# A change to a kernel

A Trainium2 kernel in Tile for eight cores. Each change is traced through the code before it is run; then its result is given, and at the end why.

## The inputs

From the reference program:

~~~python
D_MODEL = 1024
BATCH = 1
SEQ = 512
DEPTH = 1
D_RNN = D_MODEL
RNN_BLOCKS = 8
RNN_BLOCK_W = D_RNN // RNN_BLOCKS
CONV_RNN = 4
RG_LRU_C = 8.0
DIFF_HEADS = 4
DIFF_HEAD_DIM = 64
DIFF_QK = DIFF_HEADS * 2 * DIFF_HEAD_DIM
DIFF_WIDTH = DIFF_HEADS * 2 * DIFF_HEAD_DIM
FOX_HEADS = 8
FOX_HEAD_DIM = 64
FOX_WIDTH = FOX_HEADS * FOX_HEAD_DIM
N_BUCKETS = 32
MAX_EXACT = N_BUCKETS // 2
MAX_DISTANCE = 128
Q_BLOCK = 128
D_FF = ((8 * D_MODEL // 3 + 127) // 128) * 128
CONV_FFN = 3
N_BRANCH = 3
EPS = 1e-6
IN_WIDTHS = (D_RNN, D_RNN, DIFF_QK, DIFF_QK, DIFF_WIDTH, FOX_WIDTH, FOX_WIDTH, FOX_WIDTH, FOX_HEADS, N_BRANCH * D_MODEL)
N_IN = int(sum(IN_WIDTHS))
IN_SPLITS = tuple(int(v) for v in np.cumsum(IN_WIDTHS)[:-1])
kernel_name = "hybrid_rglru_diffattn_fox_gated_trunk"
~~~

The reference program's inputs, by name, type and shape, before any split over the cores:

~~~text
x: bfloat16 [1, 512, 1024]
norm1_g: bfloat16 [1, 1024]
w_in: bfloat16 [1, 1024, 8200]
rnn_conv_w: bfloat16 [1, 4, 1024]
rnn_conv_b: bfloat16 [1, 1024]
rg_w_r: bfloat16 [1, 8, 128, 128]
rg_b_r: bfloat16 [1, 1024]
rg_w_i: bfloat16 [1, 8, 128, 128]
rg_b_i: bfloat16 [1, 1024]
rg_a: bfloat16 [1, 1024]
diff_lq1: bfloat16 [1, 64]
diff_lk1: bfloat16 [1, 64]
diff_lq2: bfloat16 [1, 64]
diff_lk2: bfloat16 [1, 64]
diff_subln_g: bfloat16 [1, 128]
rel_bias: bfloat16 [32, 4]
fox_b_f: bfloat16 [1, 8]
gate_b: bfloat16 [1, 3, 1024]
w_br_rnn: bfloat16 [1, 1024, 1024]
w_br_diff: bfloat16 [1, 512, 1024]
w_br_fox: bfloat16 [1, 512, 1024]
w_out: bfloat16 [1, 1024, 1024]
norm2_g: bfloat16 [1, 1024]
ffn_up: bfloat16 [1, 1024, 5632]
ffn_conv_w: bfloat16 [1, 3, 5632]
ffn_conv_b: bfloat16 [1, 5632]
ffn_down: bfloat16 [1, 2816, 1024]
final_g: bfloat16 [1024]
~~~

## The kernel

This version passes the check below. Parts that the changes do not touch are left out, as marked.

~~~python
import math
import numpy as np
import ml_dtypes
import concourse.bass as bass
import concourse.tile as tile
from concourse import mybir
BF = mybir.dt.bfloat16
F32 = mybir.dt.float32
HF = mybir.dt.float16
A = mybir.AluOpType
AF = mybir.ActivationFunctionType
AX = mybir.AxisListType
C8 = ("core_a", "core_b", "hbm")
NEG = -1.0e30
LNEXP = "natural_log_exp_and_others"
TANHEXP = "exp_and_others"
def input_shard_spec():
    return {
        "rnn_conv_w": (None, None, C8),
        "rnn_conv_b": (None, C8),
        "rg_w_r": (None, C8, None, None),
        "rg_b_r": (None, C8),
# ... lines 23 to 27 left out
        "gate_b": (None, None, C8),
        "norm2_g": (None, C8),
        "final_g": (C8,),
        "w_br_rnn": (None, None, C8),
        "w_br_diff": (None, None, C8),
# ... lines 33 to 36 left out
def _bucket(n):
    if n < 16:
        return n
    v = 16 + int(np.float32(np.log(np.float32(n) / np.float32(16.0))) / np.float32(math.log(8.0)) * np.float32(16.0))
    return min(v, 31)
def _consts():
    i = np.arange(128)
# ... lines 44 to 56 left out
def kernel(tc, ins, outs):
    nc = tc.nc
    out = outs[0]
    ins = {k: v[tuple(slice(None) for _ in v.shape)] for k, v in ins.items()}
    pack, oh = _consts()
    pack_d = nc.inline_tensor(pack, name="cpack")
    oh_d = nc.inline_tensor(oh, name="coh")
    u_d = nc.dram_tensor("u_scratch", [1, 768], BF)
    NH = 2
    W = 512 // NH
    TH = 4 // NH
    LAM0 = 0.8 - 0.6 * math.exp(0.0)
    ROWS = [(0, 128), (128, 128), (256, 96)]
    with tc.sbuf_pool(name="const", bufs=1) as cp, tc.sbuf_pool(name="wts", bufs=1) as wp, \
# ... lines 71 to 73 left out
        x_t = [ap_.tile([128, 1024], BF, name=f"x_t{t}", tag=f"row{t}") for t in range(4)]
        xs = ins["x"][0].rearrange("(t p) c -> p t c", p=128)
        cpk = cp.tile([128, 4, 128], BF, name="cpk")
        mhalf = cp.tile([128, 8], F32, name="mhalf")
        nc.vector.memset(mhalf[:], -0.5)
        for t in (0, 1):
            nc.sync.dma_start(out=x_t[t][:], in_=xs[:, t, :])
        nc.scalar.dma_start(out=cpk[:, 0, :], in_=pack_d[:, 0:128])
        nc.scalar.preload_act_table_set(LNEXP)
        pid = nc.partition_id()
        w_in = ins["w_in"][0]
        def wslice(dst, src, off, n):
            nc.sync.dma_start(out=dst, in_=src[:, bass.ds(off, n)].rearrange("(k p) c -> p k c", p=128))
        w_v = wp.tile([128, 8, 193], BF, name="w_v")
        w_xr = wp.tile([128, 8, 128], BF, name="w_xr", tag="w_xr")
        wslice(w_v[:, :, 192:193], w_in, pid + 5120, 1)
        wslice(w_v[:, :, 0:128], w_in, (pid // 2) * 128 + 3072, 128)
        wslice(w_v[:, :, 128:192], w_in, pid * 64 + 4608, 64)
        for t in (3, 2):
            nc.sync.dma_start(out=x_t[t][:], in_=xs[:, t, :])
        wslice(w_xr[:], w_in, pid * 128, 128)
        bf_c = cp.tile([128, 1], BF, name="bf_c")
        nc.sync.dma_start(out=bf_c[:], in_=ins["fox_b_f"].to_broadcast([128, 1]))
        relc = cp.tile([33, 1], BF, name="relc")
        nc.vector.memset(relc[32:33, :], NEG)
        nc.sync.dma_start(out=relc[0:32, :], in_=ins["rel_bias"])
        oh_sb = cp.tile([33, 768], BF, name="oh_sb")
        nc.sync.dma_start(out=oh_sb[:], in_=oh_d[:, :])
        NP = 12
        prow = cp.tile([NP, 128], BF, name="prow")
        g1row = cp.tile([8, 128], BF, name="g1row")
        nc.gpsimd.dma_start(out=g1row[:], in_=ins["norm1_g"][0].rearrange("(a b) -> a b", b=128))
        nc.gpsimd.dma_start(out=prow[0:1, :], in_=ins["rg_a"])
        nc.gpsimd.dma_start(out=prow[1:5, :], in_=ins["rnn_conv_w"][0])
        nc.gpsimd.dma_start(out=prow[5:6, :], in_=ins["rnn_conv_b"])
        nc.gpsimd.dma_start(out=prow[6:7, :], in_=ins["rg_b_r"])
        nc.gpsimd.dma_start(out=prow[7:8, :], in_=ins["rg_b_i"])
        nc.gpsimd.dma_start(out=prow[8:11, :], in_=ins["gate_b"][0])
        nc.gpsimd.dma_start(out=prow[11:12, :], in_=ins["diff_subln_g"])
        BUFS = {"mm": 2, "s": 2, "t": 2, "o": 2}
        def psum(tag, shape=(128, 512), dt=F32):
            return pp.tile(list(shape), dt, name=tag, tag=tag, bufs=BUFS[tag])
        def mm_ps(shape=(128, 512)):
            return psum("mm", shape)
        yr_all = [rp.tile([128, 8, 256], HF, name=f"yr_all{c}") for c in range(2)]
        yd_all = [rp.tile([128, 8, 128], HF, name=f"yd_all{c}") for c in range(2)]
        yf_all = [rp.tile([64, 8, 256], HF, name=f"yf_all{c}") for c in range(2)]
        m_all = [rp.tile([128, 8, W], BF, name=f"m_all{c}") for c in range(NH)]
        x1_all = [rp.tile([128, 8, W], BF, name=f"x1_all{c}") for c in range(NH)]
        ss_all = [rp.tile([128, 8, TH], F32, name=f"ss_all{c}") for c in range(NH)]
        h_all = [[rp.tile([ROWS[j][1], 8, W], BF, name=f"h_all{c}_{j}") for j in range(3)] for c in range(NH)]
        x2_all = [rp.tile([128, 8, 128], BF, name=f"x2_all{t}") for t in range(4)]
        ss3_all = [rp.tile([128, 8, 1], F32, name=f"ss3_all{t}") for t in range(4)]
        shared = [*yr_all, *yd_all, *yf_all, *m_all, *x1_all, *ss_all, *[t for l in h_all for t in l], *x2_all, *ss3_all]
        with tc.collective(replica_groups=[list(range(8))], shared_outs=[t[:] for t in shared], sems=NH * 9 + 8) as cc:
            sem_i = [0]
            def ag(dst, src, pat="R p f -> S p R f"):
                k = sem_i[0]
                sem_i[0] += 1
                inc = cc.remote_dma_broadcast_einops(dst, src, remote_sem=cc.sems[k], repeat=pat)
                cc.wait_inc(cc.sems[k], inc, acquire=[dst])
            ident, anti, maskn, tri = (cpk[:, i, :] for i in range(4))
            def wtile(name, n=128, tag=None):
                return wp.tile([128, 8, n], BF, name=name, tag=tag or name)
            ident16 = cp.tile([128, 128], HF, name="ident16")
            onesb = cp.tile([128, 128], BF, name="onesb")
            nc.vector.memset(onesb[:], 1.0)
            wz = ap_.tile([128, 512], BF, name="wz", tag="kT")
            nc.vector.memset(wz[:], 0.0)
            ccol = ap_.tile([128, 4, 128], HF, name="ccol")
            nc.vector.memset(ccol[:], 0.0)
            qz = [ap_.tile([128, 256], HF, name=f"qz{c}") for c in range(2)]
            for c in range(2):
                nc.vector.memset(qz[c][:], 0.0)
            xp = ap_.tile([128, 515], HF, name="xp")
            nc.vector.memset(xp[:, 0:3], 0.0)
            qaug = ap_.tile([128, 512], HF, name="qaug")
            kaug = ap_.tile([128, 512], HF, name="kaug")
            nc.vector.memset(qaug[:], 0.0)
            for i in range(3):
                wps = psum("o", (128, 512))
                nc.tensor.matmul(wps[:], lhsT=onesb[:], rhs=wz[:], start=True, stop=True)
            ss = ap_.tile([128, 4], F32, name="ss")
            rstd = ap_.tile([128, 4], F32, name="rstd")
            diag = ap_.tile([128, 4, 128], HF, name="diag")
            hT = [ap_.tile([128, 2, 512], HF, name=f"hT{i}", tag=f"hT{i}") for i in range(4)]
            rb = ap_.tile([128, 512], HF, name="rb")
            ssb = ap_.tile([128, 4], F32, name="ssb")
            junk = [ap_.tile([128, 1024], BF, name="junk", tag=f"a{k}") for k in ("v", "2")]
            def stat(t):
                nc.scalar.activation(junk[0][:, 0:512], x_t[t][:, 0:512], AF.Square, scale=1.0 / 32, accum_out=ss[:, t:t + 1])
                nc.vector.scalar_tensor_tensor(junk[1][:, 0:512], x_t[t][:, 512:1024], 1.0 / 1024, x_t[t][:, 512:1024], A.mult, A.mult, accum_out=ssb[:, t:t + 1])
            def rstd1(h):
                h2 = slice(2 * h, 2 * h + 2)
                nc.vector.scalar_tensor_tensor(ss[:, h2], ss[:, h2], 1e-6, ssb[:, h2], A.add, A.add)
                nc.gpsimd.tensor_tensor(rstd[:, h2], ss[:, h2], mhalf[:, 0:2], A.pow)
            def mkdiag(t):
                nc.vector.tensor_scalar(diag[:, t, :], ident, rstd[:, t:t + 1], None, A.mult)
            def raw_t(t, tag, cut=4):
                pss = [psum(tag, (128, n, 128), BF) for n in (cut, 8 - cut)]
                for kd in range(8):
                    dst = pss[0][:, kd, :] if kd < cut else pss[1][:, kd - cut, :]
                    nc.tensor.transpose(dst, x_t[t][:, kd * 128:(kd + 1) * 128], ident)
                return pss
            def raw_evac(t, pss, cut=4):
                ts = slice(t * 128, (t + 1) * 128)
                for k0 in range(0, cut, 2):
                    n = min(2, cut - k0)
                    nc.vector.tensor_tensor(hT[k0 // 2][:, 0:n, ts], pss[0][:, k0:k0 + n, :],
                                            g1[:, k0:k0 + n].unsqueeze(2).to_broadcast([128, n, 128]), A.mult)
                for kd in range(cut, 8):
                    nc.scalar.activation(hT[kd // 2][:, kd % 2, ts], pss[1][:, kd - cut, :], AF.Copy, scale=g1[:, kd:kd + 1])
            g1 = cp.tile([128, 8], F32, name="g1")
            stat(0)
            h0 = raw_t(0, "mm")
            gps = psum("t", (128, 8), BF)
            nc.tensor.transpose(gps[:], g1row[:], ident[0:8, 0:8])
            nc.vector.tensor_copy(g1[:], gps[:])
# ... lines 192 to 196 left out
            for i in range(4):
                wps = psum("o", (128, 512))
                nc.tensor.matmul(wps[:], lhsT=onesb[:], rhs=wz[:], start=True, stop=True)
            def ls_a(e, zz):
                nc.vector.scalar_tensor_tensor(e, zz, -1.0, zz, A.mult, A.min)
                nc.scalar.activation(e, e, AF.Exp)
            def ls_b(e):
                nc.scalar.activation(e, e, AF.Ln, bias=1.0)
            def ls_c(dst, e, zz):
                nc.vector.scalar_tensor_tensor(dst, zz, 0.0, e, A.min, A.subtract)
            nc.vector.tensor_copy(ident16[:], ident)
            ident16 = ident16[:]
            mkdiag(0)
            mkdiag(1)
            w_dk, w_dq, w_fqk, w_gr = wtile("w_dk"), wtile("w_dq"), wtile("w_fqk"), wtile("w_gr")
            w_g = wp.tile([128, 8, 3, 128], BF, name="w_g")
            wslice(w_dk[:], w_in, (pid // 2) * 128 + 2560, 128)
            wr = wp.tile([128, 2, 128], BF, name="wr")
            nc.sync.dma_start(out=wr[:, 0, :], in_=ins["rg_w_r"][0, 0])
            nc.sync.dma_start(out=wr[:, 1, :], in_=ins["rg_w_i"][0, 0])
            wslice(w_dq[:], w_in, (pid // 2) * 128 + 2048, 128)
            nc.sync.dma_start(out=cpk[:, 1:4, :], in_=pack_d[:, 128:512].rearrange("p (a b) -> p a b", a=3))
            wslice(w_gr[:], w_in, pid * 128 + 1024, 128)
            wslice(w_fqk[:, :, 0:64], w_in, pid * 64 + 3584, 64)
            wslice(w_fqk[:, :, 64:128], w_in, pid * 64 + 4096, 64)
            z = ap_.tile([128, 4], F32, name="z")
            lqk = cp.tile([128, 4, 64], BF, name="lqk")
            for i, n in enumerate(("diff_lq1", "diff_lk1", "diff_lq2", "diff_lk2")):
                nc.gpsimd.dma_start(out=lqk[:, i, :], in_=ins[n].to_broadcast([128, 64]))
            nc.gpsimd.memset(qaug[64:65, :], -1.0)
            nc.gpsimd.memset(qaug[96:97, :], -1.0)
            ups = [ap_.tile([128, 2, 514], HF, name=f"up{j}") for j in range(3)]
            for u in ups:
                nc.gpsimd.memset(u[:, :, 0:2], 0.0)
            def proj(w, ps, ks=range(8), rhs=None):
                for kd in ks:
                    nc.tensor.matmul(ps, lhsT=w[:, kd, :], rhs=(hn(kd) if rhs is None else rhs(kd)), start=(kd == 0), stop=(kd == 7))
            hN = [ap_.tile([128, 2, 512], HF, name=f"hN{i}", tag=f"row{i}") for i in range(4)]
            def norm_h(i):
                nc.vector.tensor_tensor(hN[i][:], hT[i][:], rb[:].unsqueeze(1).to_broadcast([128, 2, 512]), A.mult)
            def hn(kd, sl=slice(None)):
                return hN[kd // 2][:, kd % 2, sl]
            vv = ap_.tile([128, 4, 192], HF, name="vv")
            def vproj(t, tag):
                ps = psum(tag, (128, 193))
                for kd in range(8):
                    nc.tensor.matmul(ps[:], lhsT=hT[kd // 2][:, kd % 2, t * 128:(t + 1) * 128], rhs=w_v[:, kd, :], start=(kd == 0), stop=(kd == 7))
                return ps
            def v_evac(t, ps):
                nc.scalar.activation(vv[:, t, :], ps[:, 0:192], AF.Copy, scale=rstd[:, t:t + 1])
            def z_evac(t, ps):
                nc.vector.scalar_tensor_tensor(z[:, t:t + 1], ps[:, 192:193], rstd[:, t:t + 1], bf_c[:, 0:1], A.mult, A.add)
            fpc = cp.tile([128, 6, 4], F32, name="fpc")
            fdiag = ap_.tile([128, 3, 3, 128], HF, name="fdiag")
            pc2 = cp.tile([128, 2], F32, name="pc2")
            g2c, fgc = pc2[:, 0:1], pc2[:, 1:2]
            gd = cp.tile([128, 128], BF, name="gd")
            def prep_ffn():
                p2s = psum("s", (128, 2), BF)
                nc.tensor.transpose(p2s[:], prow2[:], ident[0:2, 0:2])
                nc.vector.tensor_copy(pc2[:], p2s[:])
                fps = psum("s", (128, 6, 4), BF)
                for g in range(2):
                    for j, (o_, n) in enumerate(ROWS):
                        nc.tensor.transpose(fps[0:n, g * 3 + j, :], fprow[:, g, o_:o_ + n], ident[0:4, 0:4])
                nc.gpsimd.memset(fpc[:], 0.0)
                for g in range(2):
                    nc.vector.tensor_copy(fpc[:, 3 * g:3 * g + 2, :], fps[:, 3 * g:3 * g + 2, :])
                    nc.vector.tensor_copy(fpc[0:96, 3 * g + 2, :], fps[0:96, 3 * g + 2, :])
                for j in range(3):
                    for i in range(3):
                        nc.gpsimd.tensor_scalar(fdiag[:, j, i, :], ident, fpc[:, j, i:i + 1], None, A.mult)
            def prep_fg():
                nc.gpsimd.tensor_scalar(gd[:], ident, fgc, None, A.mult)
            v0 = vproj(0, "s")
            h3 = raw_t(3, "t", 6)
            stat(3)
            v1 = vproj(1, "s")
            raw_evac(3, h3, 6)
            h2 = raw_t(2, "o", 5)
            nc.scalar.activation(junk[0][:, 0:512], x_t[2][:, 0:512], AF.Square, scale=1.0 / 32, accum_out=ss[:, 2:3])
            raw_evac(2, h2, 5)
            nc.vector.scalar_tensor_tensor(junk[1][:, 0:512], x_t[2][:, 512:1024], 1.0 / 1024, x_t[2][:, 512:1024], A.mult, A.mult, accum_out=ssb[:, 2:3])
            rstd1(1)
            v3 = vproj(3, "mm")
            v2 = vproj(2, "mm")
            z_evac(0, v0)
            v_evac(0, v0)
            z_evac(1, v1)
            v_evac(1, v1)
            pps = psum("t", (128, NP), BF)
            nc.tensor.transpose(pps[:], prow[:], ident[0:NP, 0:NP])
            pc = cp.tile([128, NP], F32, name="pc")
            nc.vector.tensor_copy(pc[:], pps[:])
            cw, cb = pc[:, 1:5], pc[:, 5:6]
            lnh = cp.tile([128, 1], F32, name="lnh")
            nc.gpsimd.memset(lnh[:], math.log(0.5))
            cdiag = cp.tile([128, 4, 128], HF, name="cdiag")
            for j in range(4):
                nc.vector.tensor_scalar(cdiag[:, j, :], ident, cw[:, j:j + 1], None, A.mult)
            lsa = cp.tile([128, 1], F32, name="lsa")
            lse1 = cp.tile([128, 1], F32, name="lse1")
            ls_a(lse1[:], pc[:, 0:1])
            ls_b(lse1[:])
            pch = cp.tile([128, 5], F32, name="pch")
            nc.vector.tensor_scalar(pch[:], pc[:, 6:11], 0.5, None, A.mult)
            sgl = cp.tile([128, 1], F32, name="sgl")
            nc.vector.tensor_scalar(sgl[:], pc[:, 11:12], 1.0 - LAM0, None, A.mult)
            ls_c(lsa[:], lse1[:], pc[:, 0:1])
            sp4 = cp.tile([128, 2], F32, name="sp4")
            nc.vector.tensor_scalar(sp4[:, 0:1], lsa[:], 4.0, None, A.mult)
            nc.vector.tensor_scalar(sp4[:, 1:2], lsa[:], 8.0, None, A.mult)
            xr_ps = psum("t")
            hraw = lambda kd: hT[kd // 2][:, kd % 2, :]
            proj(w_xr, xr_ps[:], range(4), hraw)
            mkdiag(2)
            mkdiag(3)
            rps_ = psum("o")
            for t in range(4):
                nc.tensor.matmul(rps_[:, t * 128:(t + 1) * 128], lhsT=onesb[:], rhs=diag[:, t, :], start=True, stop=True)
            proj(w_xr, xr_ps[:], range(4, 8), hraw)
            nc.scalar.activation(rb[:], rps_[:], AF.Copy)
            z_evac(3, v3)
            v_evac(3, v3)
            z_evac(2, v2)
            v_evac(2, v2)
            lsg = ap_.tile([128, 4], F32, name="lsg")
            lse4 = ap_.tile([128, 4], F32, name="lse4")
            nc.vector.scalar_tensor_tensor(lse4[:], z[:], -1.0, z[:], A.mult, A.min)
            nc.vector.tensor_tensor(xp[:, 3:515], xr_ps[:], rb[:], A.mult)
            u_sb = cp.tile([1, 768], BF, name="u_sb")
            for lo, n in ((0, 512), (512, 256)):
                ups_ = psum("s", (1, n))
                nc.tensor.matmul(ups_[:], lhsT=relc[:], rhs=oh_sb[:, lo:lo + n], start=True, stop=True)
                nc.scalar.activation(u_sb[:, lo:lo + n], ups_[:], AF.Copy)
            nc.sync.dma_start(out=u_d[:, :], in_=u_sb[:])
            fprow = cp.tile([4, 2, 352], BF, name="fprow")
            nc.sync.dma_start(out=fprow[0:3], in_=ins["ffn_conv_w"][0].rearrange("j (g c) -> j g c", g=2)[:, :, bass.ds(pid * 352, 352)])
            nc.sync.dma_start(out=fprow[3:4], in_=ins["ffn_conv_b"].rearrange("j (g c) -> j g c", g=2)[:, :, bass.ds(pid * 352, 352)])
            prow2 = cp.tile([2, 128], BF, name="prow2")
            nc.sync.dma_start(out=prow2[0:1, :], in_=ins["norm2_g"])
            nc.sync.dma_start(out=prow2[1:2, :], in_=ins["final_g"].unsqueeze(0))
            wslice(w_g[:, :, 1, :], w_in, pid * 128 + (5128 + 1024), 128)
            hank = cp.tile([128, 512], BF, name="hank")
            hsrc = u_d[0, bass.ds(128 - (pid % 2) * 128, 640)]
            nc.sync.dma_start(out=hank[:], in_=bass.AP(hsrc.tensor, hsrc.offset, [[1, 128], [1, 512]]))
            for b in (0, 2):
                wslice(w_g[:, :, b, :], w_in, pid * 128 + (5128 + 1024 * b), 128)
            nc.scalar.activation(lse4[:], lse4[:], AF.Exp)
            nc.scalar.activation(lse4[:], lse4[:], AF.Ln, bias=1.0)
            nc.scalar.preload_act_table_set(TANHEXP)
            norm_h(0)
            dk_ps = mm_ps()
            proj(w_dk, dk_ps[:], range(4), hraw)
            ps = mm_ps()
            for j in range(4):
                nc.tensor.matmul(ps[:], lhsT=cdiag[:, j, :], rhs=xp[:, j:j + 512], start=(j == 0), stop=(j == 3))
            xcb = ap_.tile([128, 512], HF, name="xcb")
            nc.scalar.activation(xcb[:], ps[:], AF.Identity, bias=cb)
            norm_h(1)
            proj(w_dk, dk_ps[:], range(4, 7), hraw)
            tri_t = []
            for i in range(2):
                ps = psum("o")
                nc.tensor.matmul(ps[:], lhsT=wr[:, i, :], rhs=xcb[:], start=True, stop=True)
                tt = ap_.tile([128, 512], F32, name=f"tgate{i}", tag=f"tgate{i}")
                nc.scalar.activation(tt[:], ps[:], AF.Tanh, scale=0.5, bias=pch[:, i:i + 1])
                tri_t.append(tt)
            tr, ti = tri_t
            nc.scalar.preload_act_table_set(LNEXP)
            proj(w_dk, dk_ps[:], range(7, 8), hraw)
            kT = ap_.tile([128, 512], HF, name="kT", tag="kT")
            norm_h(2)
            nc.vector.tensor_tensor(kT[:], dk_ps[:], rb[:], A.mult)
            norm_h(3)
            prep_ffn()
            prep_fg()
            av = ap_.tile([128, 512], F32, name="av", tag="av")
            a2 = ap_.tile([128, 512], F32, name="a2", tag="a2")
            nc.scalar.activation(a2[:], tr[:], AF.Exp, scale=sp4[:, 1:2], bias=sp4[:, 1:2])
            ls_c(lsg[:], lse4[:], z[:])
            lsh = ap_.tile([128, 2, 4], HF, name="lsh")
            nc.vector.tensor_copy(lsh[:, 0, :], lsg[:])
            nc.vector.tensor_tensor(lsh[:, 1, :], lsg[:], lsh[:, 0, :], A.subtract)
            nc.vector.tensor_scalar(a2[:], a2[:], 1.0 - 2.0 ** -24, None, A.min)
            ps = mm_ps((128, 256))
            half_pe = pid % 2
            proj(w_dq, ps[:], rhs=lambda kd: hn(kd).rearrange("p (a b i) -> p a b i", a=2, b=2)[:, :, bass.ds(half_pe, 1), :].rearrange("p a b i -> p a (b i)"))
            nc.vector.tensor_scalar(qz[1][64:128, :], ps[64:128, :], 0.125, None, A.mult)
            nc.vector.tensor_scalar(qz[0][0:64, :], ps[0:64, :], 0.125, None, A.mult)
            def unit_s(L, score):
                s = psum("s", (128, L))
                score(s)
                nm = tp.tile([128, 1], F32, name="nm", bufs=4)
                nc.vector.tensor_reduce(nm[:], s[:], AX.X, A.max, negate=True)
                p = tp.tile([128, 512], HF, name="p", bufs=4)
                l = tp.tile([128, 1], F32, name="l", bufs=4)
                nc.scalar.activation(p[:, 0:L], s[:], AF.Exp, bias=nm[:], accum_out=l[:])
                return p, l
            def unit_r(u):
                rl = tp.tile([128, 1], F32, name="rl", bufs=4)
                nc.vector.reciprocal(rl[:], u[1][:])
                return u[0], rl
            def unit_t(L, p, rhs, dt, act):
                pt_ps = psum("t", (128, L), dt)
                for b in range(L // 128):
                    if dt == HF:
                        nc.tensor.transpose(pt_ps[:, b * 128:(b + 1) * 128], p[:, b * 128:(b + 1) * 128], rhs)
                    else:
                        nc.tensor.matmul(pt_ps[:, b * 128:(b + 1) * 128], lhsT=p[:, b * 128:(b + 1) * 128], rhs=rhs, start=True, stop=True)
                pt = tp.tile([128, 512], HF, name="pt", bufs=3)
                if act:
                    nc.scalar.activation(pt[:, 0:L], pt_ps[:], AF.Copy)
                else:
                    nc.vector.tensor_copy(pt[:, 0:L], pt_ps[:])
                return pt
            def d_s(a, c):
                L = 256 if a == 0 else 512
                off = 256 if a == 0 else 0
                def score(s):
                    nc.tensor.matmul(s[:], lhsT=qz[c][:, a * 128:(a + 1) * 128], rhs=kT[:, 0:L], start=True, stop=False)
                    nc.tensor.matmul(s[:], lhsT=anti, rhs=hank[:, off:off + L], start=False, stop=True)
                return unit_s(L, score)
            def d_t(a, u):
                return unit_t(256 if a == 0 else 512, u[0], ident16, HF, a == 1)
            def pv(o, pt, vcols, nb, swap=False):
                for b in range(nb):
                    x_, y_ = pt[:, b * 128:(b + 1) * 128], vv[:, b, vcols]
                    nc.tensor.matmul(o, lhsT=y_ if swap else x_, rhs=x_ if swap else y_, start=(b == 0), stop=(b == nb - 1))
            yd = [ap_.tile([128, 128], HF, name=f"yd{c}") for c in range(2)]
            def d_pv1(a, u, pt):
                o = psum("o", (128, 128))
                pv(o[:], pt, slice(0, 128), 2 + 2 * a)
                rc = tp.tile([128, 1], F32, name="rc")
                nc.vector.tensor_tensor(rc[:], u[1][:], lam[:], A.mult)
                o1 = tp.tile([128, 128], F32, name="o1")
                nc.vector.tensor_scalar(o1[:], o[:], rc[:], None, A.mult)
                return o1
            def d_pv0(a, u, pt, o1):
                o = psum("o", (128, 128))
                pv(o[:], pt, slice(0, 128), 2 + 2 * a)
                od = tp.tile([128, 128], F32, name="od")
                nc.vector.scalar_tensor_tensor(od[:], o[:], u[1][:], o1[:], A.mult, A.subtract)
                return od
            def d_sq(od):
                sso = tp.tile([128, 1], F32, name="sso")
                oj = tp.tile([128, 128], F32, name="oj")
                nc.scalar.activation(oj[:], od[:], AF.Square, scale=1.0 / math.sqrt(128.0), accum_out=sso[:])
                return sso
            def d_rs(sso):
                nc.vector.tensor_scalar(sso[:], sso[:], 1e-6, None, A.add)
                rso = tp.tile([128, 1], F32, name="rso")
                nc.gpsimd.tensor_tensor(rso[:], sso[:], mhalf[:, 0:1], A.pow)
                return rso
            def d_on(od, rso):
                on = tp.tile([128, 128], HF, name="on")
                nc.vector.tensor_scalar(on[:], od[:], rso[:], None, A.mult)
                return on
            def d_out(a, on):
                tps = psum("o", (128, 128), HF)
                nc.tensor.transpose(tps[:], on[:], ident16)
                nc.vector.tensor_scalar(yd[a][:], tps[:], sgl[:], None, A.mult)
                ag(yd_all[a][:], yd[a][:])
            yf = [ap_.tile([64, 256], HF, name=f"yf{c}") for c in range(2)]
            def f_s(i):
                L = 128 * (i + 1)
                def score(s):
                    nc.tensor.matmul(s[:], lhsT=qaug[:, i * 128:(i + 1) * 128], rhs=kaug[:, 0:L], start=True, stop=False)
                    nc.tensor.matmul(s[:, L - 128:L], lhsT=ident, rhs=maskn, start=False, stop=True)
                return unit_s(L, score)
            def f_r(u):
                p, rl = unit_r(u)
                dg = tp.tile([128, 128], HF, name="dgf", bufs=2)
                nc.vector.tensor_scalar(dg[:], ident, rl[:], None, A.mult)
                return p, dg
            def f_t(i, u):
                return unit_t(128 * (i + 1), u[0], u[1][:], F32, True)
            def f_pv(i, pt):
                o = psum("o", (64, 128))
                pv(o[:], pt, slice(128, 192), i + 1, swap=True)
                nc.vector.tensor_copy(yf[i // 2][:, (i % 2) * 128:(i % 2 + 1) * 128], o[:])
                if i % 2 == 1:
                    ag(yf_all[i // 2][:], yf[i // 2][:])
            tg = [ap_.tile([128, 512], HF, name=f"tg{b}") for b in range(3)]
            def gate(b, c):
                cs = slice(c * W, (c + 1) * W)
                ps = mm_ps((128, W))
                proj(w_g[:, :, b, :], ps[:], rhs=lambda kd: hn(kd, cs))
                nc.scalar.activation(tg[b][:, cs], ps[:], AF.Tanh, scale=0.5, bias=pch[:, 2 + b:3 + b])
            hr = ap_.tile([128, 512], F32, name="hr")
            gx = ap_.tile([128, 512], F32, name="gx", tag="hT0")
            gs = ap_.tile([128, 512], F32, name="gs", tag="hT1")
            def rnn_proj(c):
                cs = slice(c * W, (c + 1) * W)
                ps = mm_ps((128, W))
                proj(w_gr, ps[:], rhs=lambda kd: hn(kd, cs))
                nc.scalar.activation(gx[:, cs], ps[:], AF.Copy)
            def rnn_sq(c):
                cs = slice(c * W, (c + 1) * W)
                nc.scalar.activation(gs[:, cs], gx[:, cs], AF.Square, scale=math.sqrt(0.044715))
            def rnn_g1(c):
                cs = slice(c * W, (c + 1) * W)
                nc.vector.scalar_tensor_tensor(gs[:, cs], gs[:, cs], 1.0, gx[:, cs], A.add, A.mult)
            def rnn_tanh(c):
                cs = slice(c * W, (c + 1) * W)
                nc.scalar.activation(gs[:, cs], gs[:, cs], AF.Tanh, scale=math.sqrt(2.0 / math.pi))
                if c == 1:
                    nc.gpsimd.tensor_scalar(gs[:, cs], gs[:, cs], 1.0, None, A.add)
                    nc.gpsimd.tensor_tensor(gs[:, cs], gs[:, cs], gx[:, cs], A.mult)
            def rnn_g2(c):
                cs = slice(c * W, (c + 1) * W)
                nc.vector.scalar_tensor_tensor(gs[:, cs], gs[:, cs], 1.0, gx[:, cs], A.add, A.mult)
            def rnn_scan(c):
                cs = slice(c * W, (c + 1) * W)
                nc.vector.tensor_tensor_scan(hr[:, cs], av[:, cs], ix[:, cs], 0.0 if c == 0 else hr[:, c * W - 1:c * W], A.mult, A.add)
            def rnn_out(c):
                cs = slice(c * W, (c + 1) * W)
                yr = ap_.tile([128, W], HF, name=f"yr{c}")
                nc.vector.scalar_tensor_tensor(yr[:], gs[:, cs], 0.5, hr[:, cs], A.mult, A.mult)
                ag(yr_all[c][:], yr[:])
            w_brd = wp.tile([128, 4, 128], BF, name="w_brd")
            nc.sync.dma_start(out=w_brd[:], in_=ins["w_br_diff"][0].rearrange("(k p) c -> p k c", p=128))
            w_brr = wtile("w_brr", tag="w_xr")
            nc.sync.dma_start(out=w_brr[:], in_=ins["w_br_rnn"][0].rearrange("(k p) c -> p k c", p=128))
            w_brf = wp.tile([64, 8, 128], BF, name="w_brf")
            nc.sync.dma_start(out=w_brf[:], in_=ins["w_br_fox"][0].rearrange("(k p) c -> p k c", p=64))
            w_o = wtile("w_o", tag="w_dk")
            nc.sync.dma_start(out=w_o[:], in_=ins["w_out"][0].rearrange("(k p) c -> p k c", p=128))
            xo_sb = ap_.tile([128, 4, 128], BF, name="xo_sb")
            nc.sync.dma_start(out=xo_sb[:], in_=ins["x"][0][:, bass.ds(pid * 128, 128)].rearrange("(t p) c -> p t c", p=128))
            w_up = wp.tile([128, 8, 2, 352], BF, name="w_up")
            wslice(w_up[:, :, 0, :], ins["ffn_up"][0], pid * 352, 352)
            wslice(w_up[:, :, 1, :], ins["ffn_up"][0], pid * 352 + 2816, 352)
            w_dn = wp.tile([128, 8, 3, 128], BF, name="w_dn")
            dn = ins["ffn_down"][0].rearrange("(r q) c -> q r c", q=352)
            def load_dn(j):
                o_, n = ROWS[j]
                nc.gpsimd.dma_start(out=w_dn[0:n, :, j, :], in_=dn[o_:o_ + n])
            xoT = ap_.tile([128, 512], BF, name="xoT")
            fgb = cp.tile([128, 128], F32, name="fgb")
            xog = ap_.tile([128, 512], F32, name="xog", tag="hT2")
            g2h = cp.tile([128, 1], F32, name="g2h")
            def prep_xo():
                tps = psum("o", (128, 512), BF)
                for t in range(4):
                    nc.tensor.transpose(tps[:, t * 128:(t + 1) * 128], xo_sb[:, t, :], ident)
                nc.vector.tensor_copy(xoT[:], tps[:])
                nc.vector.tensor_scalar(xog[:], xoT[:], g2c, None, A.mult)
                nc.vector.tensor_scalar(g2h[:], g2c, 0.5, None, A.mult)
            def prep_fgb():
                gps = psum("o", (128, 128))
                nc.tensor.matmul(gps[:], lhsT=onesb[:], rhs=gd[:], start=True, stop=True)
                nc.vector.tensor_copy(fgb[:], gps[:])
            ydv = [y[:].rearrange("p (h b) i -> p h b i", b=2) for y in yd_all]
            bm = {}
            def branches_a(c):
                cs = slice(c * W, (c + 1) * W)
                m0 = ap_.tile([128, W], HF, name=f"m0_{c}")
                m1 = ap_.tile([128, W], HF, name=f"m1_{c}")
                def diff():
                    ps0 = mm_ps((128, W))
                    for h in range(4):
                        nc.tensor.matmul(ps0[:], lhsT=w_brd[:, h, :], rhs=ydv[c][:, h], start=(h == 0), stop=(h == 3))
                    nc.vector.scalar_tensor_tensor(m0[:], tg[1][:, cs], 1.0, ps0[:], A.add, A.mult)
                def rnn():
                    ps1 = mm_ps((128, W))
                    for r in range(8):
                        nc.tensor.matmul(ps1[:], lhsT=w_brr[:, r, :], rhs=yr_all[c][:, r, :], start=(r == 0), stop=(r == 7))
                    nc.vector.scalar_tensor_tensor(m1[:], tg[0][:, cs], 1.0, ps1[:], A.add, A.mult)
# ... lines 566 to 568 left out
            def branches_b(c):
                cs = slice(c * W, (c + 1) * W)
                m0, m1 = bm[c]
                nc.vector.tensor_tensor(m0[:], m0[:], m1[:], A.add)
                ps2 = mm_ps((128, W))
                for r in range(8):
                    nc.tensor.matmul(ps2[:], lhsT=w_brf[:, r, :], rhs=yf_all[c][:, r, :], start=(r == 0), stop=(r == 7))
                nc.vector.scalar_tensor_tensor(m1[:], tg[2][:, cs], 1.0, ps2[:], A.add, A.mult)
                mb = ap_.tile([128, W], BF, name=f"mb{c}")
                nc.vector.tensor_tensor(mb[:], m0[:], m1[:], A.add)
                ag(m_all[c][:], mb[:])
            x1n = ap_.tile([128, 4, 128], F32, name="x1n", tag="tgate0")
            x1_ = [None] * NH
            def x1_send(c):
                cs = slice(c * W, (c + 1) * W)
                ps = psum("o", (128, W))
                for r in range(8):
                    nc.tensor.matmul(ps[:], lhsT=w_o[:, r, :], rhs=m_all[c][:, r, :], start=(r == 0), stop=(r == 7))
                x1b = ap_.tile([128, W], BF, name=f"x1b{c}")
                nc.vector.scalar_tensor_tensor(x1b[:], ps[:], g2h[:], xog[:, cs], A.mult, A.add)
                ag(x1_all[c][:], x1b[:])
                x1 = ap_.tile([128, W], F32, name=f"x1_{c}", tag=f"mw0_{c}")
                nc.vector.scalar_tensor_tensor(x1[:], ps[:], 0.5, xoT[:, cs], A.mult, A.add)
                x1s = ap_.tile([128, W], HF, name=f"x1s{c}")
# ... lines 593 to 595 left out
            def ss_send(c, x1s):
                sps = psum("o", (128, TH))
                for t in range(TH):
                    nc.tensor.matmul(sps[:, t:t + 1], lhsT=x1s[:, t * 128:(t + 1) * 128], rhs=onesb[:, 0:1], start=True, stop=True)
                ssp = ap_.tile([128, TH], F32, name=f"ssp{c}")
                nc.scalar.activation(ssp[:], sps[:], AF.Copy)
                ag(ss_all[c][:], ssp[:])
            x1h_ = [None] * NH
            def x1_half(c):
                x1h_[c] = ap_.tile([128, W], HF, name=f"x1h{c}")
                nc.gpsimd.tensor_copy(x1h_[c][:], x1_[c][:])
            def x1_nat(c):
                x1h = x1h_[c]
                tps = psum("t", (128, W), HF)
                for t in range(TH):
                    nc.tensor.transpose(tps[:, t * 128:(t + 1) * 128], x1h[:, t * 128:(t + 1) * 128], ident16)
                nc.scalar.activation(x1n[:, c * TH:(c + 1) * TH, :].rearrange("p t c -> p (t c)"), tps[:], AF.Copy)
            rsb = [None] * NH
            dgs = [None] * NH
            def rstd2_a(c):
                ss2 = ap_.tile([128, TH], F32, name=f"ss2_{c}")
                nc.vector.tensor_reduce(ss2[:], ss_all[c][:].rearrange("p r t -> p t r"), AX.X, A.add)
                nc.vector.tensor_scalar(ss2[:], ss2[:], 1.0 / 1024, 1e-6, A.mult, A.add)
                rs2 = ap_.tile([128, TH], F32, name=f"rs2_{c}")
                nc.gpsimd.tensor_tensor(rs2[:], ss2[:], mhalf[:, 0:TH], A.pow)
                dgs[c] = []
                for t in range(TH):
                    dg = tp.tile([128, 128], HF, name="dg", bufs=4)
                    nc.vector.tensor_scalar(dg[:], ident, rs2[:, t:t + 1], None, A.mult)
                    dgs[c].append(dg)
            def rstd2_b(c):
                rps = psum("o", (128, W))
                for t in range(TH):
                    nc.tensor.matmul(rps[:, t * 128:(t + 1) * 128], lhsT=onesb[:], rhs=dgs[c][t][:], start=True, stop=True)
                r_ = ap_.tile([128, W], F32, name=f"rsb{c}", tag=f"mw1_{c}")
                nc.scalar.activation(r_[:], rps[:], AF.Copy)
                rsb[c] = r_
            def up_mm(c, j, gs_=(0, 1), ps=None):
                o_, n = ROWS[j]
                ps = ps if ps is not None else mm_ps((128, 2, W))
                for g in gs_:
                    for kd in range(8):
                        nc.tensor.matmul(ps[0:n, g, :], lhsT=w_up[:, kd, g, o_:o_ + n], rhs=x1_all[c][:, kd, :], start=(kd == 0), stop=(kd == 7))
                return ps
            def up_evac(c, j, ps):
                n, b = ROWS[j][1], c * W
                nc.vector.tensor_tensor(ups[j][0:n, :, 2 + b:2 + b + W], ps[0:n], rsb[c][0:n, :].unsqueeze(1).to_broadcast([n, 2, W]), A.mult)
            def taps(c, j):
                n, b = ROWS[j][1], c * W
                u, k = ups[j], 3 + j
                uv = tp.tile([128, W], HF, name="uv", bufs=3)
                nc.scalar.activation(uv[0:n, :], u[0:n, 1, 2 + b:2 + b + W], AF.Identity, scale=fpc[0:n, k, 2:3], bias=fpc[0:n, k, 3:4])
                nc.vector.scalar_tensor_tensor(uv[0:n, :], u[0:n, 1, 1 + b:1 + b + W], fpc[0:n, k, 1:2], uv[0:n, :], A.mult, A.add)
                nc.vector.scalar_tensor_tensor(uv[0:n, :], u[0:n, 1, b:b + W], fpc[0:n, k, 0:1], uv[0:n, :], A.mult, A.add)
                return uv
            def conv(c, j):
                n, b = ROWS[j][1], c * W
                u = ups[j]
                cps_ = psum("s", (128, W))
                for i in range(3):
                    nc.tensor.matmul(cps_[0:n, :], lhsT=fdiag[0:n, j, i, 0:n], rhs=u[0:n, 0, b + i:b + i + W], start=(i == 0), stop=(i == 2))
                ug = tp.tile([128, W], HF, name="ug", bufs=3)
                nc.scalar.activation(ug[0:n, :], cps_[0:n, :], AF.Gelu_apprx_tanh, bias=fpc[0:n, j, 3:4])
                return ug
            def hsend(c, j, ug, uv):
                n = ROWS[j][1]
                hh = ap_.tile([n, W], BF, name=f"hh{c}{j}")
                nc.vector.tensor_tensor(hh[:], ug[0:n, :], uv[0:n, :], A.mult)
                ag(h_all[c][j][:], hh[:])
            dps = [[None] * TH for _ in range(NH)]
            def down(c, j, ts=None):
                for t in (range(TH) if ts is None else ts):
                    if j == 0:
                        dps[c][t] = psum("to"[c], (128, 128))
                    for r in range(8):
                        nc.tensor.matmul(dps[c][t][:], lhsT=h_all[c][j][:, r, t * 128:(t + 1) * 128], rhs=w_dn[0:ROWS[j][1], r, j, :],
                                         start=(j == 0 and r == 0), stop=(j == 2 and r == 7))
            def x2_send(c, t):
                g = c * TH + t
                x2 = ap_.tile([128, 128], F32, name=f"x2_{g}", tag=f"x2_{g}")
                nc.vector.tensor_tensor(x2[:], dps[c][t][:], x1n[:, g, :], A.add)
                x2b = ap_.tile([128, 128], BF, name=f"x2b{g}")
                ss3 = ap_.tile([128, 1], F32, name=f"ss3_{g}")
                j2 = tp.tile([128, 128], F32, name="j2", tag="oj")
                nc.vector.tensor_tensor(x2b[:], x2[:], fgb[:], A.mult)
                nc.scalar.activation(j2[:], x2[:], AF.Square, scale=1.0 / 32, accum_out=ss3[:])
                ag(ss3_all[g][:], ss3[:])
                ag(x2_all[g][:], x2b[:])
            sd4_ = [None] * 4
            def final_s(g):
                j3 = tp.tile([128, 8], F32, name="j3")
                ss4 = ap_.tile([128, 1], F32, name=f"ss4_{g}")
                nc.scalar.activation(j3[:], ss3_all[g][:, :, 0], AF.Identity, bias=eps8[:], accum_out=ss4[:])
                sd4_[g] = ap_.tile([128, 1], F32, name=f"sd4_{g}")
                nc.scalar.activation(sd4_[g][:], ss4[:], AF.Sqrt)
            def final(g, act=False):
                rs4 = ap_.tile([128, 1], F32, name=f"rs4_{g}")
                nc.vector.reciprocal(rs4[:], sd4_[g][:])
                of_ = ap_.tile([128, 8, 128], BF, name=f"of{g}", tag=f"row{g}")
                if act:
                    nc.scalar.activation(of_[:], x2_all[g][:], AF.Copy, scale=rs4[:])
                else:
                    nc.vector.tensor_scalar(of_[:], x2_all[g][:], rs4[:], None, A.mult)
                nc.sync.dma_start(out=out[0, g * 128:(g + 1) * 128, :], in_=of_[:].rearrange("p r c -> p (r c)"))
            nc.scalar.activation(a2[:], a2[:], AF.Ln, scale=-1.0, bias=1.0)
            rnn_proj(0)
            nc.scalar.activation(a2[:], a2[:], AF.Exp, scale=0.5, bias=lnh[:])
            cps = psum("t", (128, 4))
            for v in range(2):
                nc.tensor.matmul(cps[:], lhsT=tri, rhs=lsh[:, v, :], start=(v == 0), stop=False)
                for t in range(3):
                    nc.tensor.matmul(cps[:, t + 1:4], lhsT=onesb[:], rhs=lsh[:, v, t:t + 1].to_broadcast([128, 3 - t]), start=False, stop=(v == 1 and t == 2))
            nc.vector.tensor_copy(ccol[:, :, 64:65], cps[:].unsqueeze(2))
            nc.vector.tensor_tensor(ccol[:, :, 96:97], cps[:].unsqueeze(2), ccol[:, :, 64:65], A.subtract)
            uA1 = d_s(0, 1)
            uA0 = d_s(0, 0)
            cck = psum("o")
            for t in range(4):
                nc.tensor.matmul(cck[:, t * 128:(t + 1) * 128], lhsT=ccol[:, t, :], rhs=ident16, start=True, stop=True)
            nc.scalar.activation(kaug[64:128, :], cck[64:128, :], AF.Copy)
            lprod = cp.tile([128, 2, 64], F32, name="lprod")
            nc.vector.tensor_tensor(lprod[:], lqk[:, 0:4:2, :], lqk[:, 1:4:2, :], A.mult)
            lsum = cp.tile([128, 2], F32, name="lsum")
            nc.vector.tensor_reduce(lsum[:], lprod[:], AX.X, A.add)
            lexp = cp.tile([128, 2], F32, name="lexp")
            nc.scalar.activation(lexp[:], lsum[:], AF.Exp)
            rnn_sq(0)
            fq_ps = mm_ps()
            proj(w_fqk, fq_ps[:])
            nc.scalar.preload_act_table_set(TANHEXP)
            ix = ap_.tile([128, 512], F32, name="ix")
# ... lines 727 to 729 left out
            lam = cp.tile([128, 1], F32, name="lam")
            nc.vector.tensor_tensor(lam[:], lexp[:, 0:1], lexp[:, 1:2], A.subtract)
            nc.vector.tensor_scalar(lam[:], lam[:], LAM0, None, A.add)
            nc.vector.tensor_scalar(qaug[0:64, :], fq_ps[0:64, :], 0.125, None, A.mult)
            nc.scalar.activation(kaug[0:64, :], fq_ps[64:128, :], AF.Copy)
            ptA1 = d_t(0, uA1)
            ptA0 = d_t(0, uA0)
# ... lines 737 to 796 left out
            eps8 = cp.tile([128, 1], F32, name="eps8")
            nc.gpsimd.memset(eps8[:], 1e-6 / 8)
            gdum = cp.tile([128, 1], F32, name="gdum")
# ... lines 800 to 867 left out
~~~

## The check

Each version is built for the chip and then run in the instruction-level simulator with its race detector on. The run must end, and the outputs must be finite and agree with the reference within bounds. A version can fail by a data race, a semaphore race, a deadlock, NaN or inf, wrong values, a read of memory that it has not written, or a refusal by the build. The simulator fills memory that was never written with NaN and refuses most reads of bytes that still belong to an earlier tile. Tile gives a tile its slot at its first write; tiles of one tag take their slots in the order in which the code first writes them, while other ready work may be reordered; a deadlock over slots is found when the kernel is built.

## Change 1, to the kernel above

~~~diff
--- before.py
+++ after.py
@@ -214,11 +214,15 @@
             wr = wp.tile([128, 2, 128], BF, name="wr")
             nc.sync.dma_start(out=wr[:, 0, :], in_=ins["rg_w_r"][0, 0])
             nc.sync.dma_start(out=wr[:, 1, :], in_=ins["rg_w_i"][0, 0])
+            fprow = cp.tile([4, 2, 352], BF, name="fprow")
+            nc.sync.dma_start(out=fprow[0:3], in_=ins["ffn_conv_w"][0].rearrange("j (g c) -> j g c", g=2)[:, :, bass.ds(pid * 352, 352)])
+            nc.sync.dma_start(out=fprow[3:4], in_=ins["ffn_conv_b"].rearrange("j (g c) -> j g c", g=2)[:, :, bass.ds(pid * 352, 352)])
+            prow2 = cp.tile([2, 128], BF, name="prow2")
+            nc.sync.dma_start(out=prow2[0:1, :], in_=ins["norm2_g"])
+            nc.sync.dma_start(out=prow2[1:2, :], in_=ins["final_g"].unsqueeze(0))
             wslice(w_dq[:], w_in, (pid // 2) * 128 + 2048, 128)
             nc.sync.dma_start(out=cpk[:, 1:4, :], in_=pack_d[:, 128:512].rearrange("p (a b) -> p a b", a=3))
             wslice(w_gr[:], w_in, pid * 128 + 1024, 128)
-            wslice(w_fqk[:, :, 0:64], w_in, pid * 64 + 3584, 64)
-            wslice(w_fqk[:, :, 64:128], w_in, pid * 64 + 4096, 64)
             z = ap_.tile([128, 4], F32, name="z")
             lqk = cp.tile([128, 4, 64], BF, name="lqk")
             for i, n in enumerate(("diff_lq1", "diff_lk1", "diff_lq2", "diff_lk2")):
@@ -280,10 +284,6 @@
             rstd1(1)
             v3 = vproj(3, "mm")
             v2 = vproj(2, "mm")
-            z_evac(0, v0)
-            v_evac(0, v0)
-            z_evac(1, v1)
-            v_evac(1, v1)
             pps = psum("t", (128, NP), BF)
             nc.tensor.transpose(pps[:], prow[:], ident[0:NP, 0:NP])
             pc = cp.tile([128, NP], F32, name="pc")
@@ -291,6 +291,31 @@
             cw, cb = pc[:, 1:5], pc[:, 5:6]
             lnh = cp.tile([128, 1], F32, name="lnh")
             nc.gpsimd.memset(lnh[:], math.log(0.5))
+            u_sb = cp.tile([1, 768], BF, name="u_sb")
+            for lo, n in ((0, 512), (512, 256)):
+                ups_ = psum("s", (1, n))
+                nc.tensor.matmul(ups_[:], lhsT=relc[:], rhs=oh_sb[:, lo:lo + n], start=True, stop=True)
+                nc.scalar.activation(u_sb[:, lo:lo + n], ups_[:], AF.Copy)
+            nc.sync.dma_start(out=u_d[:, :], in_=u_sb[:])
+            wslice(w_fqk[:, :, 0:64], w_in, pid * 64 + 3584, 64)
+            wslice(w_fqk[:, :, 64:128], w_in, pid * 64 + 4096, 64)
+            hank = cp.tile([128, 512], BF, name="hank")
+            hsrc = u_d[0, bass.ds(128 - (pid % 2) * 128, 640)]
+            nc.sync.dma_start(out=hank[:], in_=bass.AP(hsrc.tensor, hsrc.offset, [[1, 128], [1, 512]]))
+            wslice(w_g[:, :, 1, :], w_in, pid * 128 + (5128 + 1024), 128)
+            for b in (0, 2):
+                wslice(w_g[:, :, b, :], w_in, pid * 128 + (5128 + 1024 * b), 128)
+            z_evac(0, v0)
+            v_evac(0, v0)
+            z_evac(1, v1)
+            v_evac(1, v1)
+            mkdiag(2)
+            mkdiag(3)
+            z_evac(3, v3)
+            z_evac(2, v2)
+            lsg = ap_.tile([128, 4], F32, name="lsg")
+            lse4 = ap_.tile([128, 4], F32, name="lse4")
+            nc.vector.scalar_tensor_tensor(lse4[:], z[:], -1.0, z[:], A.mult, A.min)
             cdiag = cp.tile([128, 4, 128], HF, name="cdiag")
             for j in range(4):
                 nc.vector.tensor_scalar(cdiag[:, j, :], ident, cw[:, j:j + 1], None, A.mult)
@@ -298,6 +323,15 @@
             lse1 = cp.tile([128, 1], F32, name="lse1")
             ls_a(lse1[:], pc[:, 0:1])
             ls_b(lse1[:])
+            xr_ps = psum("t")
+            hraw = lambda kd: hT[kd // 2][:, kd % 2, :]
+            proj(w_xr, xr_ps[:], range(6), hraw)
+            rps_ = psum("o")
+            for t in range(4):
+                nc.tensor.matmul(rps_[:, t * 128:(t + 1) * 128], lhsT=onesb[:], rhs=diag[:, t, :], start=True, stop=True)
+            proj(w_xr, xr_ps[:], range(6, 8), hraw)
+            nc.scalar.activation(rb[:], rps_[:], AF.Copy)
+            nc.vector.tensor_tensor(xp[:, 3:515], xr_ps[:], rb[:], A.mult)
             pch = cp.tile([128, 5], F32, name="pch")
             nc.vector.tensor_scalar(pch[:], pc[:, 6:11], 0.5, None, A.mult)
             sgl = cp.tile([128, 1], F32, name="sgl")
@@ -306,45 +340,11 @@
             sp4 = cp.tile([128, 2], F32, name="sp4")
             nc.vector.tensor_scalar(sp4[:, 0:1], lsa[:], 4.0, None, A.mult)
             nc.vector.tensor_scalar(sp4[:, 1:2], lsa[:], 8.0, None, A.mult)
-            xr_ps = psum("t")
-            hraw = lambda kd: hT[kd // 2][:, kd % 2, :]
-            proj(w_xr, xr_ps[:], range(4), hraw)
-            mkdiag(2)
-            mkdiag(3)
-            rps_ = psum("o")
-            for t in range(4):
-                nc.tensor.matmul(rps_[:, t * 128:(t + 1) * 128], lhsT=onesb[:], rhs=diag[:, t, :], start=True, stop=True)
-            proj(w_xr, xr_ps[:], range(4, 8), hraw)
-            nc.scalar.activation(rb[:], rps_[:], AF.Copy)
-            z_evac(3, v3)
-            v_evac(3, v3)
-            z_evac(2, v2)
-            v_evac(2, v2)
-            lsg = ap_.tile([128, 4], F32, name="lsg")
-            lse4 = ap_.tile([128, 4], F32, name="lse4")
-            nc.vector.scalar_tensor_tensor(lse4[:], z[:], -1.0, z[:], A.mult, A.min)
-            nc.vector.tensor_tensor(xp[:, 3:515], xr_ps[:], rb[:], A.mult)
-            u_sb = cp.tile([1, 768], BF, name="u_sb")
-            for lo, n in ((0, 512), (512, 256)):
-                ups_ = psum("s", (1, n))
-                nc.tensor.matmul(ups_[:], lhsT=relc[:], rhs=oh_sb[:, lo:lo + n], start=True, stop=True)
-                nc.scalar.activation(u_sb[:, lo:lo + n], ups_[:], AF.Copy)
-            nc.sync.dma_start(out=u_d[:, :], in_=u_sb[:])
-            fprow = cp.tile([4, 2, 352], BF, name="fprow")
-            nc.sync.dma_start(out=fprow[0:3], in_=ins["ffn_conv_w"][0].rearrange("j (g c) -> j g c", g=2)[:, :, bass.ds(pid * 352, 352)])
-            nc.sync.dma_start(out=fprow[3:4], in_=ins["ffn_conv_b"].rearrange("j (g c) -> j g c", g=2)[:, :, bass.ds(pid * 352, 352)])
-            prow2 = cp.tile([2, 128], BF, name="prow2")
-            nc.sync.dma_start(out=prow2[0:1, :], in_=ins["norm2_g"])
-            nc.sync.dma_start(out=prow2[1:2, :], in_=ins["final_g"].unsqueeze(0))
-            wslice(w_g[:, :, 1, :], w_in, pid * 128 + (5128 + 1024), 128)
-            hank = cp.tile([128, 512], BF, name="hank")
-            hsrc = u_d[0, bass.ds(128 - (pid % 2) * 128, 640)]
-            nc.sync.dma_start(out=hank[:], in_=bass.AP(hsrc.tensor, hsrc.offset, [[1, 128], [1, 512]]))
-            for b in (0, 2):
-                wslice(w_g[:, :, b, :], w_in, pid * 128 + (5128 + 1024 * b), 128)
             nc.scalar.activation(lse4[:], lse4[:], AF.Exp)
             nc.scalar.activation(lse4[:], lse4[:], AF.Ln, bias=1.0)
             nc.scalar.preload_act_table_set(TANHEXP)
+            v_evac(3, v3)
+            v_evac(2, v2)
             norm_h(0)
             dk_ps = mm_ps()
             proj(w_dk, dk_ps[:], range(4), hraw)
@@ -367,10 +367,10 @@
             proj(w_dk, dk_ps[:], range(7, 8), hraw)
             kT = ap_.tile([128, 512], HF, name="kT", tag="kT")
             norm_h(2)
-            nc.vector.tensor_tensor(kT[:], dk_ps[:], rb[:], A.mult)
-            norm_h(3)
             prep_ffn()
             prep_fg()
+            norm_h(3)
+            nc.vector.tensor_tensor(kT[:], dk_ps[:], rb[:], A.mult)
             av = ap_.tile([128, 512], F32, name="av", tag="av")
             a2 = ap_.tile([128, 512], F32, name="a2", tag="a2")
             nc.scalar.activation(a2[:], tr[:], AF.Exp, scale=sp4[:, 1:2], bias=sp4[:, 1:2])
~~~

### Trace

1. The diff in order.
 - Hunk 1: `fprow` and `prow2` with their four sync DMAs move up beside `wr`; the two `w_fqk` loads leave.
 - Hunk 2: `z_evac`/`v_evac` of v0 and v1 leave (PSUM tag "s").
 - Hunk 3: `u_sb`, its two `ups_` matmuls (tag "s"), the `u_d` store, `w_fqk`, `hank` and `w_g` loads arrive; then the v0/v1 evacuations, `mkdiag(2)`, `mkdiag(3)`, `z_evac` of 3 and 2, and the first `lse4` op.
 - Hunk 4: `xr_ps` (tag "t"), `rps_` (tag "o"), `rb` and `xp` arrive, split 6/2 instead of 4/4.
 - Hunk 5: the old copies go; `v_evac(3)` and `v_evac(2)` (tag "mm") land after the TANHEXP preload.
 - Hunk 6: `prep_ffn`, `prep_fg` and `norm_h(3)` go before the `kT` multiply.

2. `fprow` and `prow2`. Are the names bound before use? `prep_ffn` reads them as closure names and is called after `norm_h(2)`, long after both assignments. Rows 0:3 and 3:4 of `fprow` and rows 0:1 and 1:2 of `prow2` are all written, so `fprow[:, g, o_:o_ + n]` and `prow2[:]` read filled bytes. Both tiles have their own tag in `cp`; the space is unchanged.

3. Tag "s", two slots. From v0 on, the first writes in code order are: v0, v1, `ups_` with n=512, `ups_` with n=256, then p2s and fps. Formerly v0 and v1 were evacuated before `ups_`; now the matmul `nc.tensor.matmul(ups_[:], lhsT=relc[:], ...)` stands in front of `z_evac(0, v0)` and `v_evac(0, v0)`, which free v0's slot. Is this a cycle?
 The first `ups_` needs v0 released, hence `z_evac(0)` on VectorE and `v_evac(0)` on ScalarE. Those need v0, `rstd[:, 0:1]`, `bf_c`, `z` and `vv`. None of these depends on `ups_`, `u_sb`, `u_d` or `hank`. The second `ups_` can take v1's slot after v1's two readers, with the same inputs at column 1. The writer of `rstd` columns 0:2 is not printed, but it feeds `mkdiag(0)`, which the code puts ahead of this.

4. Could engine order close the cycle instead? On ScalarE the `u_sb` copy precedes `v_evac(0)` in the code. With code order forced, the copy would wait for `ups_`, `ups_` for v0's slot, and v0's slot for `v_evac(0)` behind the copy. Tile, however, fixes only the order of first writes within a tag; other ready work may be reordered, so `v_evac(0)`, ready as soon as `rstd` is, can be put ahead of a copy that is not ready. The same holds for PE: `pps` and `xr_ps` need no "s" slot. For sync, the `u_d` store waits and the ready loads may pass. No dependency loop remains, though this is the narrowest place of the change.

5. Tag "mm": v3 and v2 hold both slots until `v_evac(3)` and `v_evac(2)`. The next "mm" tile is `dk_ps`, after both in the code; no "mm" tile is first written between. Then come `dk_ps`, the conv `ps`, and the dq `ps`, which can take the slot of the conv `ps`, freed by the `xcb` activation, still earlier in the code.

6. Tags "t" and "o". "t": h3's pair, read by `raw_evac(3)`; then `pps`, read into `pc`; then `xr_ps`, read by the `xp` multiply. "o": h2's pair, `rps_`, then the gate tiles. The xr group has kd 0..5, then 6 and 7: start at 0, stop at 7, with `rps_` in another tile and hence another bank. Clearing the `has_written` bits of `rps_` cannot touch xr, since the Trainium skill's page on PSUM limits a clear to one bank.

7. Values. `lse4` reads all of `z`; columns 0, 1, 3, 2 are written before it. `rps_` reads `diag` 0..3; `mkdiag(2)` and `mkdiag(3)` follow `rstd1(1)`. `xp` needs `rb`, written just before. `cw` comes from `pc`, set above.

8. `v_evac` under the new table set: `AF.Copy`, which the Trainium skill's page on ScalarE lists in every set. Result unaffected.

9. `u_d` to `hank`: the store still precedes the load in the code, now with two loads between instead of five. Is the spacing what ordered them? Same-queue DMAs are not ordered by the skill, so the ordering must be a tracked dependency on `u_d`; distance plays no part. The load's extent is 127 + 511 within 640, as before.

10. Hunk 6: `prep_ffn` needs two "s" slots after both `ups_`, freed by the `u_sb` copies. `norm_h(3)` writes tag "row3", whose `x_t[3]` readers are all earlier. `kT` takes `wz`'s slot, whose matmuls are earlier. Each operand keeps its engine.

11. Nothing certain was found. The riskiest access is the first `ups_` write before v0's readers; it closes because `z_evac(0, v0)` and `v_evac(0, v0)` need nothing from it and may be scheduled first. The forecast is a pass, with a slot deadlock at build as the residual risk.

Verdict before the run: it passes the check (chance of passing: 75 in 100).

### Result

The version deadlocked.

~~~text
concourse.bass_interp.DeadlockException: Deadlock detected!
Tile s_393 (needed by I-394, InstMatmult from kernel.py::297) is waiting for a slot of tag 's' (without tag= or offset=, a tile's tag is its name) of pool 'ps' (bufs=2); all of that tag's slots are held by s_313, s_334.
Tile w_brr_544 (needed by I-545, InstDMACopy from kernel.py::520) is waiting for a slot of tag 'w_xr' of pool 'wts' (bufs=1); all of that tag's slots are held by w_xr_133.
Tile w_o_548 (needed by I-549, InstDMACopy from kernel.py::524) is waiting for a slot of tag 'w_dk' of pool 'wts' (bufs=1); all of that tag's slots are held by w_dk_272.
If the tiles on a line above must be live at the same time, raise bufs= for their tag or give some of them another tag.
Core 0, ins I-395, InstActivation from kernel.py::298 deadlocked waiting for instruction I-394, InstMatmult from kernel.py::297 to complete in instruction I-395
Core 0, ins I-397, InstMatmult from kernel.py::297 deadlocked waiting for instruction I-394, InstMatmult from kernel.py::297 to start in instruction I-397
Core 0, ins I-398, InstActivation from kernel.py::298 deadlocked waiting for instruction I-397, InstMatmult from kernel.py::297 to complete in instruction I-398
Core 0, ins I-398, InstActivation from kernel.py::298 deadlocked waiting for instruction I-395, InstActivation from kernel.py::298 to start in instruction I-398
Core 0, ins I-399, InstDMACopy from kernel.py::299 deadlocked waiting for instruction I-398, InstActivation from kernel.py::298 to complete in instruction I-399
Core 0, ins I-399, InstDMACopy from kernel.py::299 deadlocked waiting for instruction I-395, InstActivation from kernel.py::298 to complete in instruction I-399
Core 0, ins I-403, InstDMACopy from kernel.py::304 deadlocked waiting for instruction I-399, InstDMACopy from kernel.py::299 to complete in instruction I-403
[cut]
~~~

## Trying a fix

The message, cut at its end, says that `s_393`, the first `ups_` written by I-394 at line 297, finds both slots of tag 's' held by `s_313` and `s_334`, which are v0 and v1. Change 1 put the two `u_sb` copies in front of `v_evac(0, v0)` and `v_evac(1, v1)`, also on ScalarE. I-395 waits for I-394, and I-398 waits for I-395 to start, so the queued copy holds ScalarE's later work. I-394 waits for v0's release, which needs `v_evac(0, v0)` behind that copy. Step 4 described this ring and dismissed it by reordering. `w_xr_133` and `w_dk_272` are held because their projections follow on TensorE. A repair must place both tiles' readers before `ups_`; placed directly before `u_sb`, they keep every other move. Tag 'mm' has its readers before `dk_ps` already.

~~~diff
--- before.py
+++ after.py
@@ -292,4 +292,8 @@
             lnh = cp.tile([128, 1], F32, name="lnh")
             nc.gpsimd.memset(lnh[:], math.log(0.5))
+            z_evac(0, v0)
+            v_evac(0, v0)
+            z_evac(1, v1)
+            v_evac(1, v1)
             u_sb = cp.tile([1, 768], BF, name="u_sb")
             for lo, n in ((0, 512), (512, 256)):
@@ -306,8 +310,4 @@
             for b in (0, 2):
                 wslice(w_g[:, :, b, :], w_in, pid * 128 + (5128 + 1024 * b), 128)
-            z_evac(0, v0)
-            v_evac(0, v0)
-            z_evac(1, v1)
-            v_evac(1, v1)
             mkdiag(2)
             mkdiag(3)
~~~

With the four evacuations ahead of `u_sb`, v0 and v1 are released without anything from `ups_`, and the ring opens even in strict engine order. No tile or byte of space is added. The remaining risk is a second ring hidden by the first, in tag 'mm' or around `prep_ffn`; there v3 and v2 are read before `dk_ps`, and both `u_sb` copies precede the transposes. A pass is likely. Chance of passing: 90 in 100.

The patched version passed the check.

The run confirms that this placement removes the deadlock and that no other one was behind it, though the patched version was not run on a chip. The patch cures the fault for the check. It gives up only the delay of the four evacuations. "A repair must place both tiles' readers before `ups_`" is too strong: `ups_` could also leave tag "s" for a tag whose held tiles are read earlier, such as "o".

## Why change 1 failed

The deciding rule comes from the message: one ScalarE copy waits for the other "to start", so code order held on that engine, and a releasing read placed behind a blocked one cannot free its slot. The paired matmuls do not show this alone, as both are first writes of one tag. The printed part of the message has no line for `v_evac(0, v0)`; the patched run, in which only the four evacuations moved, ties the fault to their place. Before the change, the four evacuations stood ahead of `ups_`.

On a chip. The build stops while the instructions are being ordered, so no program exists and nothing reaches a chip.

The trace in hindsight. Step 4 went wrong. It wrote out the cycle and then dismissed it because `v_evac(0)` "can be put ahead of a copy that is not ready". Other ready work may be reordered, but not on an engine where code order holds: `v_evac(0, v0)` needed no data from the loop and the build still deadlocked, so "No dependency loop remains" could not be relied on.

Step 3's test, that the readers depend on nothing from `ups_`, looked at data alone and left out the engine queue. Step 11 repeats both errors.

The printed code was enough to find the risk: two slots, two live tiles, a third first write, and the release of `v0` in an `nc.scalar.activation` placed after another that reads the third tile. Steps 5 and 6 on "mm", "t" and "o" are unaffected, and the patched version showed no second fault.

To carry over. When a change moves a tile's first write ahead of the evacuations of older tiles of the same tag, count the live slots, and check whether a releasing read sits, on its own engine, behind an instruction that waits for the new tile, directly or through others. If every slot is live, a release that the new tile needs sits so, and code order holds on that engine, expect a deadlock and do not rely on reordering to break it.
